# A change to a kernel

A Trainium2 kernel in raw Bass. Each change is traced through the code before it is run; then its result is given, and at the end why.

## The inputs

From the reference program:

~~~python
D_MODEL = 1024
BATCH = 1
SEQ = 512
DEPTH = 2
DEC_BATCH = 8
DEC_SEQ = 8
PAST_LEN = 4096
PAGE_SIZE = 128
HEAD_DIM = 64
H_A = 8
H_B = 8
H_C = D_MODEL // HEAD_DIM
D_A = H_A * HEAD_DIM
D_B = H_B * HEAD_DIM
D_C = H_C * HEAD_DIM
LORA_W = 64
LORA_A = 64
LORA_G = 128
RW_SPLITS = (D_A, 2 * D_A, 3 * D_A, 3 * D_A + LORA_W, 3 * D_A + LORA_W + LORA_A)
RW_COLS = 3 * D_A + LORA_W + LORA_A + LORA_G
FOX_COLS = 3 * D_B + H_B
EVEN_COLS = RW_COLS + FOX_COLS
ODD_COLS = 3 * D_C
D_FF = 4 * D_MODEL
DIL_PAIRS = ((128, 1), (512, 4), (2048, 16))
MAX_WINDOW = max(w for w, _ in DIL_PAIRS)
Q_BLOCK = 128
ROPE_THETA = 10000.0
NORM_EPS = 1e-6
LNX_EPS = 64e-5
ATTN_SCALE = HEAD_DIM ** -0.5
N_EVEN = (DEPTH + 1) // 2
N_ODD = DEPTH // 2
f32 = jnp.float32
kernel_name = "rwkv7_fox_dilated_hybrid_step"
~~~

The reference program's inputs, by name, type and shape:

~~~text
x_prompt: float32 [1, 512, 1024]
x_sample: float32 [8, 8, 1024]
cache_fox_k: float32 [1, 320, 128, 8, 64]
cache_fox_v: float32 [1, 320, 128, 8, 64]
cache_fox_logf: float32 [1, 320, 128, 8]
state_rwkv_wkv: float32 [1, 8, 8, 64, 64]
state_rwkv_shift: float32 [1, 8, 1792]
state_dil_k: float32 [1, 8, 2048, 16, 64]
state_dil_v: float32 [1, 8, 2048, 16, 64]
page_table: int32 [8, 32]
c_prompt: float32 [1, 1024]
c_sample: float32 [8, 1024]
ada_w: float32 [2, 2, 1024, 3072]
ada_b: float32 [2, 2, 3072]
norm_pre: float32 [2, 2, 1024]
norm_post: float32 [2, 2, 1024]
mlp_up: float32 [2, 1024, 4096]
mlp_down: float32 [2, 4096, 1024]
ev_w_in: float32 [1, 1024, 3336]
ev_w_out: float32 [1, 1024, 1024]
rw_mu: float32 [1, 1792]
rw_w0: float32 [1, 512]
rw_w2: float32 [1, 64, 512]
rw_a0: float32 [1, 512]
rw_a2: float32 [1, 64, 512]
rw_g2: float32 [1, 128, 512]
rw_k_k: float32 [1, 512]
rw_k_a: float32 [1, 512]
rw_r_k: float32 [1, 8, 64]
rw_lnx_w: float32 [1, 512]
rw_lnx_b: float32 [1, 512]
fox_b_f: float32 [1, 8]
od_w_in: float32 [1, 1024, 3072]
od_w_out: float32 [1, 1024, 1024]
~~~

## The kernel

This version passes the check below. Parts that the changes do not touch are left out, as marked.

~~~python
from contextlib import ExitStack
import numpy as np
import concourse.bass as bass
from concourse import mybir
P = 128
D = 1024
KC = D // P
NPR = 512
NSEQ, NNEW = 8, 8
NDEC = NSEQ * NNEW
TOK = NPR + NDEC
HALF = TOK // 2
NTILE = NPR // P
HD = 64
DA = 512
RWC, FXC, ODC = 14, 12, 24
RW_COLS = RWC * P
PAGES, PAGE = 32, 128
FF = 4096
DILT = 10
WIN = 2048
SCALE = HD ** -0.5
NEG = -1e30
NW = 4
# ... lines 25 to 29 left out
F16 = mybir.dt.float16
# ... lines 31 to 36 left out
def shape_constants():
# ... lines 38 to 103 left out
    def pack(d):
        at, n = {}, 0
# ... lines 106 to 109 left out
    pair = {}
# ... lines 111 to 120 left out
    def __init__(self, eng, sem, start=0):
        self.eng, self.sem, self.base, self.n = eng, sem, start, 0
# ... lines 123 to 130 left out
def build_trunk(nc, I, O):
    top = ExitStack()
    count = [0]
    live = []
    def sem(name):
        count[0] += 1
        live.append(nc.alloc_semaphore(name=f"{name}_{count[0]}"))
        return live[-1]
# ... lines 139 to 152 left out
    def sb(scope, name, shape, dt=F32):
        count[0] += 1
        return scope.enter_context(nc.sbuf_tensor(f"{name}_{count[0]}", shape, dt))
    bank = [top.enter_context(nc.psum_tensor(f"bank{i}", [P, 512], F32)) for i in range(8)]
# ... lines 157 to 162 left out
    wring = [sb(top, f"wring{i}", [P, KC, P]) for i in range(NW)]
    cst = sb(top, "cst", [P, width(at_c)])
    C = {k: cst[:, o:o + n] for k, (o, n) in at_c.items()}
    mod = sb(top, "mod", [P, 96, 9])
    vec = sb(top, "vec", [P, 106])
    abT = sb(top, "abT", [P, 96])
    omka = sb(top, "omka", [P, 4])
    std = sb(top, "std", [P, TOK])
    rstd = sb(top, "rstd", [P, TOK])
    scT = sb(top, "scT", [P, KC, 32])
    pt_sb = sb(top, "pt_sb", [1, NSEQ * PAGES], I32)
# ... lines 174 to 181 stand in the diff
    passed = sem("passed")
    def wait_apart(eng, s, value):
        eng.wait_ge(s, value)
        eng.sem_inc(passed, 1)
# ... lines 186 to 216 left out
    def load_weights(eng, k, lo, hi):
        view, _, parts = segs[k]
        def one(i, s):
            u = place(k, s)
            wait_apart(eng, w_free, i * BODY + (u + 1))
            dst = wring[u % NW][:, :, :]
            if k in ADA:
                dst = dst.rearrange("p (a b) n -> p a (b n)", a=2)
# ... lines 225 to 234 left out
    def conditioning(subs, modrow):
# ... lines 236 to 241 left out
        def unit(pe, sub, s, out):
            w = wait_weights(pe, ADA[sub], 0, s).rearrange("p (a b) n -> p a (b n)", a=2)
            for g in range(4):
                a, half = g % 2, g // 2
# ... lines 246 to 286 left out
    def load_and_turn(decay):
        with ExitStack() as sc:
# ... lines 289 to 301 left out
            turned, c_turned, v_turned, vec_out, x_out, sig_ok, silu_ok, sct_ok = (
                sem(n) for n in ("turned", "c_turned", "v_turned", "vec_out", "x_out", "sig_ok", "silu_ok", "sct_ok"))
# ... lines 304 to 306 left out
            def as_rows(name, n):
                a = I[name]
                names = "abcd"[:len(a.shape)]
                return a.rearrange(f"{' '.join(names)} -> ({' '.join(names)})").rearrange("(c p) -> c p", p=P)
            pgc = sb(sc, "pgc", [P, 6 * P])
            pg16 = sb(sc, "pg16", [P, 6 * P], F16)
# ... lines 313 to 320 stand in the diff
                    sp.dma_start(crow[0:1, :], I["c_prompt"]).then_inc(c_in, 16)
                    sp.dma_start(crow[1:9, :], I["c_sample"]).then_inc(c_in, 16)
                    sp.dma_start(cst[:, :], I["cst_common"]).then_inc(cst_in, 16)
                    sp.dma_start(xrow[:, 0:4, :], I["x_prompt"][0].rearrange("(t p) n -> p t n", p=P)).then_inc(x_in, 16)
                    sp.dma_start(xrow[0:NDEC, 4, :], I["x_sample"].rearrange("b t n -> (b t) n")).then_inc(x_in, 16)
                    load_weights(sp, ADA[0], 0, NW)
                    sp.dma_start(pgc[:, :], I["cst_pages"]).then_inc(pg_in, 16)
                    stream(sp, ADA[0])
                @block.tensor
                def _(pe):
# ... lines 331 to 358 left out
                    def turn_pages(g, heads):
# ... lines 360 to 367 left out
                        for h in heads:
                            for b in range(4):
                                rows = slice(32 * b, 32 * b + 32)
                                v = lfp[g][rows, :].rearrange("p (j h) -> p h j", h=8)
                                last = nc.tensor.matmul(bank[b][:, h * 64:(h + 1) * 64], v[:, h, :], C["pages"][rows, :], start=True, stop=True,
                                                        tile_position=(32 * b, 0))
# ... lines 374 to 455 left out
                        cond["copy"](dve, nc.vector.tensor_copy, 0, c)
# ... lines 457 to 481 left out
    def dec(ap):
        return ap.rearrange("p (b t) -> p b t", b=NSEQ)
# ... lines 484 to 495 left out
    def inverse(dve, std_ok, done):
        for h in range(2):
            cols = slice(h * HALF, (h + 1) * HALF)
# ... lines 499 to 508 left out
    def renorm(sub, add, whole=False, root_known=False):
        high, rest = split_views(yT)
# ... lines 511 to 582 left out
    def mixed_split():
        high, rest = split_views(hT)
# ... lines 585 to 597 left out
    def project_gated(k, rhs, sub, before=None, sp_last=None):
# ... lines 599 to 631 left out
    def project_split(k, rhs, copy_act, copy_dve, after_pe=None, after_act=None, after_dve=None, on_pool=None, on_sp=None, act_done=None, single=False, before=None,
                      unrolled=False, sp_last=None, between=None, load=None):
        high, rest = rhs
# ... lines 635 to 760 left out
        project_gated(k, split_views(hT), sub, before=mixed_split(), sp_last=sp_last)
    def scaled_copies(dst, scale=1 / WSCALE):
        return (lambda e, oc, ps: nc.scalar.mul(chunk_at(dst, oc, 0, HALF), ps[:, 0:HALF], scale),
                lambda e, oc, ps: nc.vector.tensor_scalar(chunk_at(dst, oc, HALF, TOK), ps[:, 0:HALF], scale, None, ALU.mult))
    def chunk_at(dst, oc, lo, hi):
        if isinstance(dst, tuple):
            first, last, n = dst
            dst, oc = (first, oc) if oc < n else (last, oc - n)
        return dst[:, ds(oc, 1), lo:hi].rearrange("p a n -> p (a n)")
    def mlp(up, down, sub):
        with ExitStack() as sc:
            uT = sb(sc, "uT", [P, FF // P, TOK])
            high, rest = split_views(uT)
# ... lines 774 to 799 left out
    def turn_rows(jobs, extra=None):
        turned, a_out, d_out = sem("row_turned"), sem("row_a"), sem("row_d")
        groups = []
        for src, c0, n, rows in jobs:
# ... lines 804 to 850 left out
    def attend_prompt(npairs, qT, kT, vrows, chunk0, bias_of, scope, S, PT, late_mask=None, out_room=None, on_sp=None, on_pool=None):
# ... lines 852 to 856 left out
        score_ok, add_ok, max_ok, exp_ok, inv_ok, dg_ok, pt_ok, ptc_ok, sum_ok, o_ok, oc_ok = (
            sem(n) for n in ("score_ok", "add_ok", "max_ok", "exp_ok", "inv_ok", "dg_ok", "pt_ok", "ptc_ok", "sum_ok", "o_ok", "oc_ok"))
        scale_ok = sem("scale_ok")
        scored = lambda U, h: bank[2 * (U % 2) + h]
        turned = lambda v: bank[4 + v % 2]
        mixed, total = bank[6], bank[7]
        with nc.Block() as block:
# ... lines 864 to 950 left out
            def _(act):
# ... lines 952 to 960 left out
                def copy_turned(U):
                    pr, qt = divmod(U, 4)
                    for h in range(2):
                        v = 2 * U + h
                        act.wait_ge(pt_ok, v + 1)
                        if qt == 0 and pr >= 2:
                            act.wait_ge(o_ok, pr - 1)
                        nc.scalar.copy(PT[pr % 2][:, h, qt:4 * qt + 1:3, :],
                                       turned(v)[:, 0:P * (qt + 1)].rearrange("p (t q) -> p t q", q=P)).then_inc(ptc_ok, 1)
# ... lines 970 to 978 left out
            def _(pool):
                for U in range(NU):
                    pr, qt = divmod(U, 4)
# ... lines 982 to 984 left out
                    if qt == 0 and pr:
                        pool.wait_ge(sum_ok, pr)
# ... lines 987 to 993 stand in the diff
        N = NSEQ * nu
        NT_ = NSEQ * nt
        NG = nu // SG
        NP = -(-NG // 2)
        lo_of = lambda p: 2 * SG * p
        hi_of = lambda p: min(2 * SG * (p + 1), nu)
        end_of = lambda p: nu + E if p == NP - 1 else hi_of(p)
# ... lines 1001 to 1015 stand in the diff
            psm = sb(sc, "psm", [P, 2, NP, W])
            csum = sb(sc, "csum", [P, 2, W])
# ... lines 1018 to 1030 stand in the diff
            def v_home(t):
                x = t - LAST
                if VR <= x < VR + KR:
# ... lines 1034 to 1040 left out
            def take_v(eng, t):
                x = t - LAST
                if VR <= x < VR + KR:
                    eng.wait_ge(kt_ok, (NT_ - KR + x - VR + 1) * TU)
                elif x >= VR + KR:
                    eng.wait_ge(v_used, used_up_to(t - VR - KR))
                elif t >= VR:
                    eng.wait_ge(v_used, used_up_to(t - VR))
                dst, landed, _ = v_home(t)
                load_v(eng, t, dst, landed)
            with nc.Block() as block:
                @block.sync
                def _(sp):
                    for t in range(KR, NT_):
                        sp.wait_ge(kt_ok, (t - KR + 1) * TU)
# ... lines 1056 to 1070 left out
                def _(pe):
                    def turn(n):
                        t, part = divmod(n, TU)
# ... lines 1074 to 1102 stand in the diff
                        st, o = ST[s % 2], mixed[s % 2]
                        if u0 % (2 * SG) == 0:
                            pe.wait_ge(exp_ok, s * NP + u0 // (2 * SG) + 1)
                        if u0 == 0:
                            if s >= 2:
                                pe.wait_ge(o_out, (s - 1) * E)
                            else:
                                pe.wait_ge(clear, 2)
                        for u in range(u0, u0 + SG):
                            n = s * nu + u
                            t, part = divmod(n, TU)
# ... lines 1114 to 1119 left out
                        last.then_inc(v_used, 1)
                        if u0 + SG == nu:
                            for e in range(E):
                                for j in range(4):
                                    nc.tensor.matmul(o[32 * j:32 * j + 16, 256 * e:256 * e + P], st[:, nu + e, 16 * j:16 * j + 16],
                                                     VNEW[:, 512 * e + j * P:512 * e + (j + 1) * P], start=False, stop=(e == E - 1),
                                                     skip_group_check=E > 1)
                            pe.wait_ge(csum_ok, s + 1)
                            for e in range(E):
# ... lines 1129 to 1132 left out
                            last.then_inc(o_ok, 1)
                    for i in range(slots):
                        if i < N:
                            turn(i)
                        n = i - LAG
                        if 0 <= n < N:
# ... lines 1139 to 1144 stand in the diff
                    pe.wait_ge(o_out, NSEQ * E)
                    for v in range(NSEQ * E):
                        last = nc.tensor.transpose(bank[v // 4][:, (v % 4) * P:(v % 4) * P + P], OD[:, v, :], ident)
# ... lines 1148 to 1167 stand in the diff
                                    exponent(s, p)
                            if r == 2:
                                for p in range(NP // 2, NP):
# ... lines 1171 to 1192 stand in the diff
                    def new_part(s):
                        new = ST[s % 2][:, nu:nu + E, :].rearrange("p e c -> p (e c)")
                        nc.vector.memset(new[NDEC:P, :], NEG).then_inc(clear, 1)
                        dve.wait_ge(new_ok, s + 1)
                        nc.vector.tensor_tensor(new[0:NDEC, :].rearrange("p (h q) -> p h q", q=8), bank[4][0:NDEC, 0:W].rearrange("p (h q) -> p h q", q=8),
                                                new_bias_of(s), ALU.add).then_inc(new_out, 1)
                        dve.wait_ge(pmx_ok, (s + 1) * NP)
                        nc.vector.tensor_reduce(cmx[:, s % 2, :], pmx[:, s % 2, :, :].rearrange("p t c -> p c t"), AX.X, ALU.max).then_inc(cmx_ok, 1)
                        dve.wait_ge(new_out, s + 1)
# ... lines 1202 to 1204 left out
                    def less(s, p):
                        dve.wait_ge(amx_ok, s + 1)
                        v = ST[s % 2][:, lo_of(p):end_of(p), :].rearrange("p (t e) c -> p t (e c)", e=E)
                        nc.vector.tensor_tensor(v, v, amx[:, s % 2, :].unsqueeze(1).to_broadcast([P, (end_of(p) - lo_of(p)) // E, W]),
                                                ALU.subtract).then_inc(sub_ok, 1)
                    def part_sum(s, p):
# ... lines 1211 to 1213 left out
                        nc.vector.tensor_reduce(psm[:, s % 2, p, :].rearrange("p (e c) -> p e c", e=E),
                                                ST[s % 2][:, lo_of(p):end_of(p), :].rearrange("p (t e) c -> p e c t", e=E), AX.X, ALU.add).then_inc(psm_ok, 1)
                        if p == NP - 1:
                            dve.wait_ge(psm_ok, (s + 1) * NP)
                            if s >= 2:
                                dve.wait_ge(o_ok, s - 1)
                            nc.vector.tensor_reduce(csum[:, s % 2, :], psm[:, s % 2, :, :].rearrange("p t c -> p c t"), AX.X, ALU.add).then_inc(csum_ok, 1)
                    def normalise(s):
                        o = mixed[s % 2][:, :].rearrange("p (e c) -> p e c", c=256)
                        dve.wait_ge(o_ok, s + 1)
                        nc.vector.reciprocal(ainv[:, s % 2, :], o[:, 0:E, P]).then_inc(inv_ok, 1)
                        dve.wait_ge(inv_ok, s + 1)
                        for e in range(E):
                            nc.vector.tensor_scalar(OD[:, s * E + e, :], o[:, e, 0:P], ainv[:, s % 2, e:e + 1], None, ALU.mult).then_inc(o_out, 1)
# ... lines 1228 to 1241 stand in the diff
                                    less(s, p)
                            if r == 1:
                                for p in range(NP // 2, NP):
# ... lines 1245 to 1248 left out
                        if n >= 0 and n % nu == nu - 1:
                            normalise(n // nu)
                    dve.wait_ge(back_ok, 1)
                    for vb in range(2 * E):
                        nb = 4 // E
                        for half_ in range(E):
                            for hp in range(2):
                                c, col = chunk0 + 4 * half_, NPR + vb * nb * 8
                                src = bank[vb][64 * hp:64 * hp + 64, :].rearrange("d (b e j r) -> d e j b r", b=nb, e=E, j=4)[:, half_, :, :, 8 * hp:8 * hp + 8]
                                dst = yT[64 * hp:64 * hp + 64, c:c + 4, col:col + nb * 8].rearrange("d j (b q) -> d j b q", b=nb)
# ... lines 1259 to 1286 stand in the diff
            lfrows = sb(outer, "lfrows", [P, 5, 8])
            krows = sb(outer, "krows", [P, 5, 512])
            vT = sb(outer, "vT", [P, 4, TOK])
# ... lines 1290 to 1294 left out
            def load_page(cache):
                src = I[cache][0].rearrange("n p h d -> n p (h d)")
                def load(eng, n, dst, done):
                    for a in range(2):
                        page = eng.value_load(pt_sb[0:1, 2 * n + a:2 * n + a + 1], min_val=0, max_val=319)
                        eng.dma_start(dst[a:P:2, :], src[ds(page, 1), :, :].rearrange("a (p e) n -> (a p) (e n)", e=2)).then_inc(done, 16)
                return load
            load_k, load_v = load_page("cache_fox_k"), load_page("cache_fox_v")
# ... lines 1303 to 1308 left out
            def first_values(pool):
                for t in range(2):
                    load_v(pool, t, V_home[t], v_first[t])
            with ExitStack() as sc:
                qkT = sb(sc, "qkT", [P, 8, TOK])
                vrows = sb(sc, "vrows", [P, 5, 512])
                lf = std[0:8, :]
                t1, t2 = hT[0:8, 0, :], hT[0:8, 1, :]
                ncum = rstd[0:8, 0:NPR]
                minus = flat(hT)[0:8, 2 * TOK:2 * TOK + 8 * P].rearrange("p (h n) -> p h n", h=8)
# ... lines 1319 to 1325 stand in the diff
                        for h in range(2):
                            last = nc.tensor.matmul(bank[4 + h][0:8, 0:HALF], wf[:, k, :], hT[:, k, h * HALF:(h + 1) * HALF],
                                                    start=(k == 0), stop=(k == KC - 1))
                    last.then_inc(f_mm, 1)
                def f_sum(dve, done):
                    dve.wait_ge(f_mm, 1)
                    for h in range(2):
                        nc.vector.tensor_scalar(lf[:, h * HALF:(h + 1) * HALF], bank[4 + h][0:8, 0:HALF], bf_sb[:, 0:1], None, ALU.add).then_inc(z_ok, 1)
# ... lines 1334 to 1344 left out
                def f_scan(dve, done):
                    dve.wait_ge(z_ok, 3)
                    dve.wait_ge(e_ok, 3)
                    nc.vector.tensor_tensor(lf[:, :], t1[:, :], t2[:, :], ALU.subtract).then_inc(f_d, 1)
                    dve.wait_ge(f_d, 1)
                    nc.vector.tensor_tensor_scan(ncum[:, :], C["ones"][0:8, 0:1].to_broadcast([8, NPR]), lf[:, 0:NPR], 0.0, ALU.mult, ALU.add).then_inc(f_d, 1)
# ... lines 1351 to 1383 left out
                def act_extra(act):
                    nc.scalar.copy(split_views(hT)[0], split_views(yT)[0]).then_inc(moved, 1)
                def dve_extra(dve, a_out):
                    nc.vector.tensor_copy(split_views(hT)[1], split_views(yT)[1]).then_inc(moved, 1)
                    dve.wait_ge(a_out, 3)
                    nc.vector.tensor_copy(VNEW[0:NDEC, :], vrows[0:NDEC, 4, :]).then_inc(new_c, 1)
# ... lines 1390 to 1393 left out
                    nc.vector.tensor_tensor(nbias[:, :, :, :].rearrange("p b h q -> p b h q"),
                                            bank[5][0:NDEC, 0:8].unsqueeze(1).unsqueeze(3).to_broadcast([NDEC, NSEQ, 8, 8]),
                                            C["mask_new"][0:NDEC, :].rearrange("p (b q) -> p b q", b=NSEQ).unsqueeze(2).to_broadcast([NDEC, NSEQ, 8, 8]),
                                            ALU.add).then_inc(new_c, 1)
# ... lines 1398 to 1405 left out
                    store_tiles(sp, lfrows, O["fox_logf_p"], O["fox_logf_s"])
                turn_rows([(vT, 0, 4, lambda t: vrows[:, t, :]), (qkT, 4, 4, lambda t: krows[:, t, :])], {"pe": pe_extra, "dve": dve_extra, "act": act_extra, "sp": stores})
# ... lines 1408 to 1417 stand in the diff
            p = sb(sc, "p", [P, RWC, TOK])
# ... lines 1419 to 1424 stand in the diff
            early = sc.enter_context(ExitStack())
            later = sb(sc, "later", [P, 2048])
# ... lines 1427 to 1430 left out
            shT = sb(sc, "shT", [P, RWC, NSEQ])
# ... lines 1432 to 1437 left out
            dif, lerp, lst = sem("dif"), sem("lerp"), flat(bonus)[0:9, 0:RW_COLS]
            ends = sb(early, "ends", [P, RWC, 9])
            shrow = e[:, :, :, :].rearrange("p a b c -> p (a b c)")[0:NSEQ, 2 * TOK:2 * TOK + RW_COLS]
            dd = e[:, :, :, :].rearrange("p a b c -> p (a b) c")
            diff = lambda c: (d[:, c, :] if c < 12 else dd[:, c - 12, :])
            st_dif = Steps(nc.vector, dif)
# ... lines 1444 to 1449 stand in the diff
                    last = nc.tensor.transpose(bank[4][:, 8 * c:8 * c + 8], shrow[:, c * P:(c + 1) * P], ident[0:8, 0:8])
                last.then_inc(sh_t, 1)
# ... lines 1452 to 1457 left out
            def mix(dve, c):
# ... lines 1459 to 1467 left out
                nc.vector.scalar_tensor_tensor(pc, dc, vec[:, V_MU + c:V_MU + c + 1], pc, ALU.mult, ALU.add).then_inc(lerp, 1)
# ... lines 1469 to 1486 left out
            def copy_ends(act):
                for g in range(4):
                    n = 512 if g < 3 else 256
                    act.wait_ge(l_t, g + 1)
                    nc.scalar.copy(lst[:, g * 512:g * 512 + n], bank[4 + g][0:9, 0:n]).then_inc(l_o, 1)
# ... lines 1492 to 1498 left out
            halves = [(c, h, slice(h * HALF, (h + 1) * HALF)) for c in range(4) for h in range(2)]
            with nc.Block() as block:
# ... lines 1501 to 1508 left out
                def _(pe):
                    def lora_job(j):
                        kind, c = jobs[j]
                        pe.wait_ge(lo, j + 1)
                        r = slice(0, 64) if kind == 0 else slice(64, 128) if kind == 1 else slice(0, 128)
                        w = (lora, lora, g2)[kind][r, c * P:(c + 1) * P]
                        src = (tw, p[64:128, 12, :], tg)[kind]
# ... lines 1516 to 1521 stand in the diff
                        lora_job(j)
                        if j in group_behind:
                            cond["group"](pe, 1, group_behind[j])
                        if j == 3:
                            pe.wait_ge(kk2, 1)
                            for i, (c, h, cols) in enumerate(halves):
                                if i >= 2:
                                    pe.wait_ge(n1, i - 1)
                                nc.tensor.matmul(bank[6 + h][:, 0:HALF], C["blockones"], e[:, c, 0, cols], start=True, stop=True).then_inc(s1, 1)
# ... lines 1531 to 1537 left out
                    for i, (c, h, cols) in enumerate(halves):
                        if i >= 4:
                            pe.wait_ge(b_o, i - 3)
                        nc.tensor.matmul(bank[i % 4][:, 0:HALF], C["blockones"], bonus[:, c, cols], start=True, stop=True).then_inc(bs, 1)
# ... lines 1542 to 1545 left out
                def _(act):
                    def lora_out(j):
                        kind, c = jobs[j]
                        act.wait_ge(lm, j + 1)
                        for h in range(2):
                            ps, cols = bank[2 * (j % 2) + h][:, 0:HALF], slice(h * HALF, (h + 1) * HALF)
# ... lines 1552 to 1649 left out
            rr, ro, uu, uo, hh, ho, pm_ok, pm_o, e_ok, e_o, s_ok, s_o, y_ok, y_o, c_ok, o_ok = (
# ... lines 1651 to 1655 left out
            with nc.Block() as block:
# ... lines 1657 to 1660 left out
                def _(pe):
# ... lines 1662 to 1669 left out
                    def matrices(t):
                        for half in range(2):
# ... lines 1672 to 1676 left out
                            for pr in (2 * half, 2 * half + 1):
                                for j, v in enumerate((kdT, bdT)):
                                    for q, hp in ((0, 0), (1, 1), (0, 1), (1, 0)):
                                        if q in chunks(t):
                                            at = 256 * (pr % 2) + 128 * j
# ... lines 1682 to 1963 left out
            with nc.Block() as block:
# ... lines 1965 to 1971 left out
                def _(pe):
# ... lines 1973 to 1992 left out
                    for j in range(4):
                        for b in (2 * j, 2 * j + 1):
                            for a in range(4):
                                at = (b % 2) * 256 + a * 64
# ... lines 1997 to 2093 left out
                def _(dve):
# ... lines 2095 to 2098 left out
                    def spread(pr, m):
                        src = row[0:NDEC, 0, :] if m == 0 else nU
# ... lines 2101 to 2171 left out
                    for c in range(4):
                        nc.vector.tensor_scalar(y[:, c, new], y[:, c, new], vec[:, V_LW + c:V_LW + c + 1], vec[:, V_LB + c:V_LB + c + 1],
                                                ALU.mult, ALU.add).then_inc(scaled, 1)
                    dve.wait_ge(scaled, 9)
                    nc.vector.tensor_tensor(y[:, :, new], y[:, :, new], bonus[:, :, new], ALU.add).then_inc(plus, 1)
# ... lines 2177 to 2179 left out
            late.close()
            recycling(project_mixed)(EVOUT, 0, all_stored)
    def dilated():
# ... lines 2183 to 2189 stand in the diff
            K_home = [flat(vT)[:, i * 1024:(i + 1) * 1024] for i in range(4)]
            k_in = [sem(f"k_in{i}") for i in range(4)]
            oc_in = sem("oc_in")
            def load_tile(name):
                src = I[name][0].rearrange("b w h d -> b w (h d)")
                early = src.rearrange("b (g r) n -> b g r n", r=16)
                def load(eng, n, dst, done):
                    seq, tile = divmod(n, DILT)
# ... lines 2198 to 2201 left out
                    eng.dma_start(dst[:, :], a).then_inc(done, 16)
                return load
            load_k, load_v = load_tile("state_dil_k"), load_tile("state_dil_v")
            def first_reads(sp):
                for t in range(4):
                    load_k(sp, t, K_home[t], k_in[t])
                all_stored(sp)
            def load_consts(sp):
                sp.dma_start(odd_consts[:, :], I["cst_odd"]).then_inc(oc_in, 16)
            with ExitStack() as sc:
# ... lines 2212 to 2218 stand in the diff
                        load_weights(sp, k, s, s + 1)
                    load_weights(sp, ODOUT, 0, NW)
# ... lines 2221 to 2271 left out
                def stores(sp, a_out, d_out):
# ... lines 2273 to 2275 left out
                    store(sp, O["dil_v_s"], VNEW[0:NDEC, :])
# ... lines 2277 to 2280 left out
                turn_rows([(vT, 0, 8, lambda t: vrows[:, t, :] if t < NTILE else VNEW), (qkT, 8, 8, lambda t: krows[:, t, :] if t < NTILE else vrows[:, t, :])],
                          {"pe": lambda pe: cond["turn"](pe, 3), "act": lambda act: None, "dve": lambda dve, a_out: cond["finish"](dve, 3), "sp": stores})
                spare = flat(hT)
# ... lines 2284 to 2291 stand in the diff
        with ExitStack() as sc:
            rows = sb(sc, "orows", [P, 5, D])
            out = O["y_prompt"].rearrange("(t p) n -> p t n", p=P)
            with nc.Block() as block:
                @block.scalar
                def _(act):
                    roots(act, bank[4:6], std1)
                    for c in range(KC):
                        act.wait_ge(turned, c + 1)
                        nc.scalar.copy(rows[:, 0:NTILE, c * P:(c + 1) * P], bank[c % 2][:, :].rearrange("p (t n) -> p t n", t=NTILE)).then_inc(row_a, 1)
                        nc.scalar.copy(rows[0:NDEC, NTILE, c * P:(c + 1) * P], bank[2 + c % 2][0:NDEC, 0:P]).then_inc(smp_a, 1)
# ... lines 2303 to 2318 left out
                def _(sp):
                    for c in range(2, KC + 1, 2):
                        cols = slice((c - 2) * P, c * P)
# ... lines 2322 to 2326 left out
    with top:
        with ExitStack() as even:
            decay = sb(even, "decay", [P, NSEQ, 8, PAGES])
# ... lines 2330 to 2365 left out
~~~

## The check

Each version is built for the chip and then run in the instruction-level simulator with its race detector on. The run must end, and the outputs must be finite and agree with the reference within bounds. A version can fail by a data race, a semaphore race, a deadlock, NaN or inf, wrong values, a read of memory that it has not written, or a refusal by the build. The simulator fills memory that was never written with NaN and refuses most reads of bytes that still belong to an earlier tile.

## Change 1, to the kernel above

~~~diff
--- before.py
+++ after.py
@@ -174,8 +174,6 @@
     pt_col = sb(top, "pt_col", [P, 2], I32)
     bf_sb = sb(top, "bf_sb", [8, 1])
     wf = sb(top, "wf", [P, KC, 8])
-    lora = sb(top, "lora", [P, DA])
-    g2 = sb(top, "g2", [P, DA])
     ident = C["ident"]
     V_MU, V_W0, V_A0, V_KK, V_KA, V_RK, V_LW, V_LB, V_PRE, V_POST = 0, 14, 18, 22, 26, 30, 34, 38, 42, 74
     eps_rms, one_col, eps_lnx, tiny = (C["small"][:, j:j + 1] for j in range(4))
@@ -313,8 +311,7 @@
             small = [(prow[o:o + n, :], as_rows(name, n)) for name, o, n in rows]
             small += [(abrow[:, :], as_rows("ada_b", 96)), (pt_sb[:, :], I["page_table"].rearrange("(o b) p -> o (b p)", o=1)),
                       (bf_sb[:, :], I["fox_b_f"].rearrange("o h -> h o")),
-                      (wf[:, :, :], I["ev_w_in"][0].rearrange("(k p) n -> p k n", p=P)[:, :, RW_COLS + 1536:RW_COLS + 1544]),
-                      (lora[0:64, :], I["rw_w2"][0]), (lora[64:128, :], I["rw_a2"][0]), (g2[:, :], I["rw_g2"][0])]
+                      (wf[:, :, :], I["ev_w_in"][0].rearrange("(k p) n -> p k n", p=P)[:, :, RW_COLS + 1536:RW_COLS + 1544])]
             with nc.Block() as block:
                 @block.sync
                 def _(sp):
@@ -987,7 +984,6 @@
                     for h in range(2):
                         nc.gpsimd.tensor_scalar(DG[h][:, qt, :], ident, rinv[:, U % SR, h:h + 1], None, ALU.mult).then_inc(dg_ok, 1)
     def attend_past(nt, E, TU, KR, VR, LEAD, chunk0, Q, KNEW, VNEW, load_k, load_v, bias_of, new_bias_of, K_home, k_in, V_home=(), v_first=(), LANDED=16):
-        QB, QH, QL = Q
         SG = 4
         nu = nt * TU
         W = 64 * E
@@ -1001,15 +997,17 @@
         NB = 4
         LAG = 2
         VLAG = nu + LEAD
+        BACK = LAG + 1
         turned = [bank[i] for i in (0, 1, 6)]
-        scored = [bank[2], bank[3]]
+        scored = [bank[2][:, 256 * i:256 * i + 256] for i in range(2)]
+        backed = [bank[3][:, 256 * i:256 * i + 256] for i in range(2)]
         mixed = [bank[5], bank[7]]
         NT = len(turned)
         with ExitStack() as sc:
             K = K_home
             V = list(V_home) + [sb(sc, f"vslot{i}", [P, 512 * TU]) for i in range(len(V_home), VR)]
-            KH = [sb(sc, f"KH{i}", [P, 512], F16) for i in range(NB)]
-            KL = [sb(sc, f"KL{i}", [P, 512], F16) for i in range(NB)]
+            KT = [sb(sc, f"KT{i}", [P, 512]) for i in range(NB)]
+            SQ = [sb(sc, f"SQ{i}", [P, 256]) for i in range(2)]
             ST = [sb(sc, f"ST{i}", [P, nu + E, 64]) for i in range(2)]
             pmx = sb(sc, "pmx", [P, 2, NP, W])
             cmx, amx = (sb(sc, n, [P, 2, W]) for n in ("cmx", "amx"))
@@ -1018,13 +1016,19 @@
             ainv = sb(sc, "ainv", [P, 2, E])
             OD = sb(sc, "OD", [P, NSEQ * E, P])
             v_in = list(v_first) + [sem(f"v_in{i}") for i in range(len(v_first), VR)]
-            kt_ok, hi_out, lo_out, sc_ok, sc_out, new_ok, new_out, v_used, o_ok, o_out = (
-                sem(n) for n in ("kt_ok", "hi_out", "lo_out", "sc_ok", "sc_out", "new_ok", "new_out", "v_used", "o_ok", "o_out"))
+            kt_ok, kt_a, kt_d, sc_ok, sq_out, bk_ok, sc_out, new_ok, new_out, v_used, o_ok, o_out = (
+                sem(n) for n in ("kt_ok", "kt_a", "kt_d", "sc_ok", "sq_out", "bk_ok", "sc_out", "new_ok", "new_out", "v_used", "o_ok", "o_out"))
             pmx_ok, cmx_ok, amx_ok, sub_ok, exp_ok, psm_ok, csum_ok, inv_ok, clear, back_ok, back_out = (
                 sem(n) for n in ("pmx_ok", "cmx_ok", "amx_ok", "sub_ok", "exp_ok", "psm_ok", "csum_ok", "inv_ok", "clear", "back_ok", "back_out"))
             slots = N + VLAG
             LAST = NT_ - nt
             assert NT_ % KR == 0 and nt >= VR
+            by_dve = lambda n: n % NB == 1
+            def wait_copied(eng, n):
+                if by_dve(n):
+                    eng.wait_ge(kt_d, n // NB + 1)
+                else:
+                    eng.wait_ge(kt_a, n // NB * (NB - 1) + max(n % NB, 1))
             def used_up_to(t):
                 return ((t + 1) * TU + SG - 1) // SG
             late = {x: sem(f"v_late{x}") for x in range(VR + KR, nt) if x % 2 == 1}
@@ -1074,29 +1078,36 @@
                         b = turned[n % NT]
                         pe.wait_ge(k_in[t % KR], LANDED * (t // KR + 1))
                         if n >= NT:
-                            pe.wait_ge(lo_out, n - NT + 1)
+                            wait_copied(pe, n - NT)
                         for j in range(4):
                             last = nc.tensor.transpose(b[:, j * P:(j + 1) * P], K[t % KR][:, 512 * part + j * P:512 * part + (j + 1) * P], ident)
                         last.then_inc(kt_ok, 1)
                     def products(n):
-                        v, i, g = n // nu * E + n % E, n % NB, n // SG
-                        pe.wait_ge(lo_out, n + 1)
+                        i, g, pair, even = n % NB, n // SG, n % SG // 2, n % 2 == 0
+                        wait_copied(pe, n)
                         if n % SG == 0 and g >= 2:
-                            pe.wait_ge(sc_out, g - 1)
+                            pe.wait_ge(sq_out, g - 1)
                         for j in range(4):
-                            o = scored[g % 2][:, (n % SG) * 64 + 16 * j:(n % SG) * 64 + 16 * j + 16]
-                            jc = slice(j * P, (j + 1) * P)
-                            nc.tensor.matmul(o, KH[i][:, jc], QH[:, v, j, :], start=True, stop=False)
-                            nc.tensor.matmul(o, KH[i][:, jc], QL[:, v, j, :], start=False, stop=False)
-                            last = nc.tensor.matmul(o, KL[i][:, jc], QH[:, v, j, :], start=False, stop=True)
+                            last = nc.tensor.matmul(scored[g % 2][32 * j:32 * j + 32, pair * P:(pair + 1) * P], Q[:, n // nu * 2 + n % 2, j, :],
+                                                    KT[i][:, j * P:(j + 1) * P], start=even, stop=not even, tile_position=(0, 32 * j),
+                                                    skip_group_check=True)
                         last.then_inc(sc_ok, 1)
+                    def turn_back(g):
+                        pe.wait_ge(sq_out, g + 1)
+                        if g >= 2:
+                            pe.wait_ge(sc_out, 2 * g - 2)
+                        for pair in range(2):
+                            cols = slice(pair * P, (pair + 1) * P)
+                            last = nc.tensor.transpose(backed[g % 2][:, cols], SQ[g % 2][:, cols], ident)
+                        last.then_inc(bk_ok, 1)
                     def new_scores(s):
                         if s:
                             pe.wait_ge(new_out, s)
                         for e in range(E):
                             for j in range(4):
-                                last = nc.tensor.matmul(bank[4][0:NDEC, 64 * e + 16 * j:64 * e + 16 * j + 16], KNEW[:, j + 4 * e, :],
-                                                        QB[:, s * E + e, j, :], start=True, stop=True)
+                                last = nc.tensor.matmul(bank[4][0:NDEC, 64 * e + 16 * j:64 * e + 16 * j + 16].rearrange("p (h q) -> p h q", h=2),
+                                                        KNEW[:, j + 4 * e, :], Q[:, s * 2 + e, j, :].rearrange("p (h b q) -> p h b q", h=2, b=2)[:, :, e, :],
+                                                        start=True, stop=True)
                         last.then_inc(new_ok, 1)
                     def values(m):
                         s, u0 = divmod(m * SG, nu)
@@ -1139,6 +1150,9 @@
                             products(n)
                             if n % nu == nu - 1:
                                 new_scores(n // nu)
+                        n = i - BACK
+                        if 0 <= n < N and n % SG == SG - 1:
+                            turn_back(n // SG)
                         n = i - VLAG
                         if n >= 0 and n % SG == SG - 1:
                             values(n // SG)
@@ -1148,20 +1162,28 @@
                     last.then_inc(back_ok, 1)
                 @block.scalar
                 def _(act):
-                    def high(n):
+                    def take_turned(n):
                         i = n % NB
                         act.wait_ge(kt_ok, n + 1)
                         if n >= NB:
                             act.wait_ge(sc_ok, n - NB + 1)
-                        nc.scalar.copy(KH[i][:, :], turned[n % NT][:, :]).then_inc(hi_out, 1)
+                        nc.scalar.copy(KT[i][:, :], turned[n % NT][:, :]).then_inc(kt_a, 1)
+                    def take_scores(g):
+                        act.wait_ge(sc_ok, (g + 1) * SG)
+                        if g >= 2:
+                            act.wait_ge(bk_ok, g - 1)
+                        nc.scalar.copy(SQ[g % 2][:, :], scored[g % 2]).then_inc(sq_out, 1)
                     def exponent(s, p):
                         st = ST[s % 2]
                         act.wait_ge(sub_ok, s * NP + p + 1)
                         nc.scalar.activation(st[:, lo_of(p):end_of(p), :], st[:, lo_of(p):end_of(p), :], ACT.Exp).then_inc(exp_ok, 1)
                     for i in range(slots):
-                        if i < N:
-                            high(i)
-                        s, r = divmod(i - LAG - nu, nu)
+                        if i < N and not by_dve(i):
+                            take_turned(i)
+                        n = i - LAG
+                        if 0 <= n < N and n % SG == SG - 1:
+                            take_scores(n // SG)
+                        s, r = divmod(i - BACK - nu, nu)
                         if 0 <= s < NSEQ:
                             if r == 1:
                                 for p in range(NP // 2):
@@ -1171,22 +1193,25 @@
                                     exponent(s, p)
                 @block.vector
                 def _(dve):
-                    def low(n):
+                    def take_turned(n):
                         i = n % NB
-                        dve.wait_ge(hi_out, n + 1)
-                        nc.vector.tensor_tensor(KL[i][:, :], turned[n % NT][:, :], KH[i][:, :], ALU.subtract).then_inc(lo_out, 1)
+                        dve.wait_ge(kt_ok, n + 1)
+                        if n >= NB:
+                            dve.wait_ge(sc_ok, n - NB + 1)
+                        nc.vector.tensor_copy(KT[i][:, :], turned[n % NT][:, :]).then_inc(kt_d, 1)
                     def half(g):
                         s, gs = divmod(g, NG)
                         if gs == 0 and s >= 2:
                             dve.wait_ge(o_ok, s - 1)
-                        dve.wait_ge(sc_ok, (g + 1) * SG)
+                        dve.wait_ge(bk_ok, g + 1)
                         u0 = gs * SG
-                        view = lambda x: x.rearrange("p (t h q) -> p t h q", t=SG // E, q=8)
-                        nc.vector.tensor_tensor(view(ST[s % 2][:, u0:u0 + SG, :].rearrange("p t c -> p (t c)")), view(scored[g % 2][:, 0:64 * SG]),
-                                                bias_of(s, u0 // E, SG // E), ALU.add).then_inc(sc_out, 1)
+                        for b in range(2):
+                            nc.vector.tensor_tensor(ST[s % 2][:, u0 + b:u0 + SG:2, :].rearrange("p a (h q) -> p a h q", q=8),
+                                                    backed[g % 2].rearrange("p (a h b q) -> p a h b q", a=2, b=2, q=8)[:, :, :, b, :],
+                                                    bias_of(s, u0, b), ALU.add).then_inc(sc_out, 1)
                         if gs % 2 == 1 or gs == NG - 1:
                             p = gs // 2
-                            dve.wait_ge(sc_out, g + 1)
+                            dve.wait_ge(sc_out, 2 * g + 2)
                             nc.vector.tensor_reduce(pmx[:, s % 2, p, :].rearrange("p (e c) -> p e c", e=E),
                                                     ST[s % 2][:, lo_of(p):hi_of(p), :].rearrange("p (t e) c -> p e c t", e=E),
                                                     AX.X, ALU.max).then_inc(pmx_ok, 1)
@@ -1228,14 +1253,14 @@
                     for o in mixed:
                         nc.vector.memset(o[:, :], 1.0).then_inc(clear, 1)
                     for i in range(slots + 1):
-                        if i < N:
-                            low(i)
-                        n = i - LAG
+                        if i < N and by_dve(i):
+                            take_turned(i)
+                        n = i - BACK
                         if 0 <= n < N and n % SG == SG - 1:
                             half(n // SG)
                             if n % nu == nu - 1:
                                 new_part(n // nu)
-                        s, r = divmod(i - LAG - nu, nu)
+                        s, r = divmod(i - BACK - nu, nu)
                         if 0 <= s < NSEQ:
                             if r == 0:
                                 for p in range(NP // 2):
@@ -1259,28 +1284,22 @@
                                 nc.vector.tensor_copy(dst, src).then_inc(back_out, 1)
                     dve.wait_ge(back_out, 4 * E * E)
     def query_steps(Q, src, halves):
-        dst, high, rest = Q
-        zero, qb_ok = sem("zero"), sem("qb_ok")
+        zero, q_ok = sem("zero"), sem("q_ok")
         def on_dve(dve):
-            n = 0
-            nc.vector.memset(dst[:, :, :, :], 0.0).then_inc(zero, 1)
+            nc.vector.memset(Q[:, :, :, :], 0.0).then_inc(zero, 1)
             dve.wait_ge(zero, 1)
-            for half in range(halves):
+            for b in range(2):
                 for j in range(4):
                     for hp in range(2):
                         r = slice(64 * hp, 64 * hp + 64)
-                        n += 1
-                        nc.vector.tensor_scalar(dst[r, half::halves, j, 8 * hp:8 * hp + 8], dec(src[r, 4 * half + j, NPR:TOK]), SCALE, None,
-                                                ALU.mult).then_inc(qb_ok, 1)
-            dve.wait_ge(qb_ok, n)
-            nc.vector.tensor_copy(high[:, :, :, :], dst[:, :, :, :]).then_inc(qb_ok, 1)
-            dve.wait_ge(qb_ok, n + 1)
-            nc.vector.tensor_tensor(rest[:, :, :, :], dst[:, :, :, :], high[:, :, :, :], ALU.subtract).then_inc(qb_ok, 1)
-            dve.wait_ge(qb_ok, n + 2)
+                        at = 16 * hp + 8 * b
+                        nc.vector.tensor_scalar(Q[r, b::2, j, at:at + 8], dec(src[r, (4 * b if halves == 2 else 0) + j, NPR:TOK]), SCALE, None,
+                                                ALU.mult).then_inc(q_ok, 1)
+            dve.wait_ge(q_ok, 16)
         return on_dve
     def fox(decay):
         with ExitStack() as outer:
-            QB, QH, QL = [sb(outer, n, [P, NSEQ, 4, 16], dt) for n, dt in (("QB", F32), ("QH", F16), ("QL", F16))]
+            Q = sb(outer, "Q", [P, 2 * NSEQ, 4, 32])
             KNEW = sb(outer, "KNEW", [P, 4, NDEC])
             VNEW = sb(outer, "VNEW", [P, 512])
             nbias = sb(outer, "nbias", [NDEC, NSEQ, 8, 8])
@@ -1319,7 +1338,7 @@
                 NB = sb(sc, "NB", [P, 8, NPR])
                 f_mm, z_ok, e_ok, f_d, nb_mm, nb_out, knew = (sem(n) for n in ("f_mm", "z_ok", "e_ok", "f_d", "nb_mm", "nb_out", "knew"))
                 first = renorm(0, False, whole=True, root_known=True)
-                steps = query_steps((QB, QH, QL), qkT, 1)
+                steps = query_steps(Q, qkT, 1)
                 def f_pe(pe, act_out, dve_out):
                     first["whole"](pe)
                     for k in range(KC):
@@ -1408,10 +1427,9 @@
                 attend_prompt(4, qkT[:, 0:4, :], qkT[:, 4:8, :], vrows, 4, lambda h, n: NB[:, h, 0:n], sc,
                               [sb(sc, f"S{i}", [P, 2, NPR]) for i in range(3)], [sb(sc, f"PT{i}", [P, 2, 13, P]) for i in range(2)], C["causal"],
                               on_sp=first_reads, on_pool=first_values)
-            def bias_of(vs, t0, n):
-                v = decay[:, vs, :, t0:t0 + n].rearrange("p h t -> p t h")
-                return v.unsqueeze(3).to_broadcast([P, n, 8, 8])
-            attend_past(PAGES // 2, 1, 2, 4, 8, 2, 4, (QB, QH, QL), KNEW, VNEW, load_k, load_v, bias_of,
+            def bias_of(vs, u0, b):
+                return decay[:, vs, :, u0 + b:u0 + 4:2].rearrange("p h a -> p a h").unsqueeze(3).to_broadcast([P, 2, 8, 8])
+            attend_past(PAGES // 2, 1, 2, 4, 8, 2, 4, Q, KNEW, VNEW, load_k, load_v, bias_of,
                         lambda s: nbias[:, s, :, :], K_home, k_in, V_home, v_first, LANDED=32)
     def rwkv():
         with ExitStack() as sc:
@@ -1419,6 +1437,9 @@
             d = sb(sc, "d", [P, 12, TOK])
             e = sb(sc, "e", [P, 4, 2, TOK])
             bonus = sb(sc, "bonus", [P, 4, TOK])
+            lora = sb(sc, "lora", [P, DA])
+            g2 = sb(sc, "g2", [P, DA])
+            lora_in = sem("lora_in")
             rc = sb(sc, "rc", [P, width(at_rw)])
             R = {k: rc[:, o:o + n] for k, (o, n) in at_rw.items()}
             S = [sb(sc, f"S{i}", [P, 4, 64]) for i in range(2)]
@@ -1444,6 +1465,9 @@
             def read_shift(sp):
                 sp.dma_start(shrow, I["state_rwkv_shift"][0]).then_inc(sh_in, 16)
                 sp.dma_start(rc[:, :], I["cst_rwkv"]).then_inc(rc_in, 16)
+                sp.dma_start(lora[0:64, :], I["rw_w2"][0]).then_inc(lora_in, 16)
+                sp.dma_start(lora[64:128, :], I["rw_a2"][0]).then_inc(lora_in, 16)
+                sp.dma_start(g2[:, :], I["rw_g2"][0]).then_inc(lora_in, 16)
             def turn_shift(pe, act_out, dve_out):
                 pe.wait_ge(sh_in, 16)
                 for c in range(RWC):
@@ -1516,6 +1540,7 @@
                         for h in range(2):
                             last = nc.tensor.matmul(bank[2 * (j % 2) + h][:, 0:HALF], w, src[:, h * HALF:(h + 1) * HALF], start=True, stop=True)
                         last.then_inc(lm, 1)
+                    pe.wait_ge(lora_in, 48)
                     pe.wait_ge(th, 2)
                     group_behind = {1: 0, 5: 1, 7: 2, 9: 3, 11: 4}
                     for j in range(12):
@@ -2183,7 +2208,7 @@
         with ExitStack() as outer:
             odd_consts = sb(outer, "odd_consts", [P, width(at_od)])
             R = {k: odd_consts[:, o:o + n] for k, (o, n) in at_od.items()}
-            QB, QH, QL = [sb(outer, n, [P, 2 * NSEQ, 4, 16], dt) for n, dt in (("QBd", F32), ("QHd", F16), ("QLd", F16))]
+            Q = sb(outer, "Qd", [P, 2 * NSEQ, 4, 32])
             KNEW = sb(outer, "KNEWd", [P, 8, NDEC])
             VNEW = sb(outer, "VNEWd", [P, D])
             vT = sb(outer, "vTd", [P, 8, TOK])
@@ -2212,7 +2237,7 @@
                 qkT = sb(sc, "qkTd", [P, 16, TOK])
                 cond = conditioning([3], [flat(hT)[:, 2 * TOK:2 * TOK + 12 * P]])
                 sw_ok, sin_ok, cos_ok, rot, nw = (sem(n) for n in ("sw_ok", "sin_ok", "cos_ok", "rot", "new_rows"))
-                steps = query_steps((QB, QH, QL), qkT, 2)
+                steps = query_steps(Q, qkT, 2)
                 def load_both(sp):
                     rest = sorted([(place(ODIN, s), ODIN, s) for s in range(NW, ODC)] + [(place(ADA[3], s), ADA[3], s) for s in range(24)])
                     for _, k, s in rest:
@@ -2284,8 +2309,8 @@
                 S = [spare[:, 3584:4608].rearrange("p (h n) -> p h n", h=2)] + [sb(sc, f"Sd{i}", [P, 2, NPR]) for i in range(2)]
                 PT = [spare[:, 0:26 * P].rearrange("p (h t q) -> p h t q", h=2, t=13), sb(sc, "PTd", [P, 2, 13, P])]
                 attend_prompt(8, qkT[:, 0:8, :], qkT[:, 8:16, :], vrows, 0, lambda h, n: R["lc_prompt"][:, NPR - n:NPR], sc, S, PT, out_room=all_stored, on_sp=first_reads)
-            attend_past(DILT, 2, 2, 4, 8, 0, 0, (QB, QH, QL), KNEW, VNEW, load_k, load_v,
-                        lambda s, t0, n: R["lc_past"].rearrange("p (t q) -> p t q", t=DILT)[:, t0:t0 + n, :].unsqueeze(2).to_broadcast([P, n, 16, 8]),
+            attend_past(DILT, 2, 2, 4, 8, 0, 0, Q, KNEW, VNEW, load_k, load_v,
+                        lambda s, u0, b: R["lc_past"].rearrange("p (t q) -> p t q", t=DILT)[:, u0 // 2:u0 // 2 + 2, :].unsqueeze(2).to_broadcast([P, 2, 8, 8]),
                         lambda s: R["lc_new"][0:NDEC, 8 * s:8 * s + 8].unsqueeze(1).to_broadcast([NDEC, 16, 8]), K_home, k_in)
     def add_and_store():
         std1, inv1, scaled, added, turned, row_a, smp_a = (sem(n) for n in ("std1", "inv1", "scaled", "added", "turned", "row_a", "smp_a"))
~~~

### Trace

1. Hunks in order.
   - `lora`, `g2` leave the top scope and their three entries leave `small`.
   - `attend_past`: `Q` becomes one tensor. `BACK = LAG + 1 = 3`; `scored` becomes two halves of `bank[2]`, `backed` two halves of `bank[3]`. F16 `KH`/`KL` become fp32 `KT` (4 slots), and `SQ` (2 slots) is new.
   - Semaphores: `kt_a`, `kt_d`, `sq_out`, `bk_ok` replace `hi_out`, `lo_out`; `by_dve` and `wait_copied` are new.
   - PE: `turn`, `products`, `new_scores` are altered, `turn_back` is new and called at `i - BACK`.
   - ACT: `take_turned`, `take_scores`; exponents move from `i - LAG - nu` to `i - BACK - nu`.
   - DVE: `take_turned`; `half` reads `backed` in two instructions; `half` and `less` move to `BACK`.
   - `query_steps`, the `Q` allocations in `fox` and `dilated`, and both `bias_of` functions are rewritten.
   - `rwkv`: `lora`, `g2`, `lora_in`, three DMAs and one PE wait.

2. Moved LoRA weights. The writers are three `sp.dma_start(...).then_inc(lora_in, 16)` lines in `read_shift`; the reader is `lora_job` on PE, behind `pe.wait_ge(lora_in, 48)`. The Trainium skill's DMA page says only the full 16 of each DMA means its data has landed; 48 needs all three in full. Rows 0:64, 64:128 and all of `g2` cover every slice `r`. Closed.

3. Copied-tile counts. `by_dve(n)` holds for n = 1, 5, 9. ACT takes 0, 2, 3, 4, 6, 7, so `kt_a` runs 1, 2, 3, 4, 5, 6. `wait_copied` asks for n=0: 0+1=1; n=2: 2; n=3: 3; n=4: 3+1=4; n=6: 5. n=1 asks `kt_d` 1, n=5 asks 2, and in `dilated` the last DVE tile n=157 asks 40. These match. Reuse of `KT[i]` waits `sc_ok >= n - 3`, which is products(n-4) complete. Closed.

4. Products. Stationary `Q[:, v, j, :]` is [128, 32], moving `KT` is [128, 128], and the output is partitions 32j to 32j+31 by 128 columns at tile position (0, 32j). All are fp32, and the PSUM output starts at its column tile as the Trainium skill's TensorE page asks. Does `start=even` destroy a neighbouring pair? Bits of the whole bank and quadrant are cleared, but each pair is start, then accumulate, with no other group opened between: n=0,1, then n=2,3. Finished data stays. Odd n adds zeros into the even rows, since `Q` is zeroed and filled only at `16*hp + 8*b` for index `b::2`. Right.

5. Layout after the turn. Row 32j+16hp+8b+q becomes column pair*128+32j+16hp+8b+q of `backed`. The view `"p (a h b q)"` with a=2, b=2, q=8 leaves h=8=2j+hp. The destination `ST[..., u0+b:u0+4:2, :]` is [P, 2, 64]. In `fox` the decay columns are u0+b and u0+b+2; in `dilated`, u//2 gives tiles u0//2 and u0//2+1, and parity picks the head half through `4*b + j`. `new_scores` picks column block e out of index `s*2+e`, with 16 columns in and out. Values and shapes agree.

6. `bank[2]` and `bank[3]`. Does PE write one half while another engine reads the other? products(4) writes `scored[1]` with no wait on `sq_out`, since g=1; take_scores(0) reads `scored[0]` once `sc_ok` reaches 4. products(4) needs `kt_a >= 4`, raised by ACT at slot 4, before its take_scores at slot 5. So a PE write and an ACT read of one bank, all quadrants, are unordered. The bytes are disjoint; the Trainium skill's PSUM page says that such an overlap collides on the chip whether or not the columns are disjoint. `bank[3]` is alike: turn_back(g) waits only `sc_out >= 2g-2`. This is a possible bank conflict, depending on overlap and on how it is checked.

7. The slot schedule, first in `fox`: LEAD=2, TU=2, nt=16, nu=32, VLAG=34. values(0) is called by PE at i-34=3, so i=37. exponent(0, 0) runs on ACT at i-3-32=1, so i=36. ACT slot 36 begins with take_turned(36), needing `kt_ok` 37, which PE raised in slot 36. PE in slot 37 can then wait for it safely.

8. The same in `dilated`: `attend_past(DILT, 2, 2, 4, 8, 0, 0, Q, ...` gives nt=10, E=2, LEAD=0, nu=20, NG=5, NP=3, and `VLAG = nu + LEAD` = 20. PE calls values(0) when `n = i - VLAG` is 3, so i=23. In it, u0=0, so `pe.wait_ge(exp_ok, s * NP + u0 // (2 * SG) + 1)` asks for `exp_ok >= 1`. The only increments of that semaphore printed are in `exponent`, called on ACT at r == 1 for p in range(NP//2)=range(1), so exponent(0, 0) is first. With BACK=3, `divmod(i - BACK - nu, nu)` gives r=1 at i=24, one slot later than before.

9. What does ACT do before it reaches that exponent? Slot 24 starts with `if i < N and not by_dve(i): take_turned(i)`. N = 8*20 = 160, and 24 % 4 = 0, so it is ACT's tile. It executes `act.wait_ge(kt_ok, 25)`. The twenty-fifth `kt_ok` comes from turn(24), which PE issues at slot 24, after slot 23 ends. PE is held in slot 23 at `exp_ok >= 1`, with `kt_ok` at 24.

10. Can anything else release it? `exp_ok` is raised only by ACT and `kt_ok` only by PE's `turn`. DVE at slot 23 has r=0 and can supply `sub_ok`, but the exponent itself sits behind ACT's wait. Both queues take their waits in program order. The old counts closed: with LAG=2, r=1 fell at i=23, and `high(23)` needed only `kt_ok` 24, which PE raises before values(0). So the cycle PE slot 23 → exponent(0, 0) → ACT take_turned(24) → turn(24) → PE slot 24 is new, and holds on every schedule.

11. Space: `KT` at 8 KiB replaces `KH` plus `KL` at 8 KiB; `SQ` adds 2 KiB; `Q` in `fox` grows from 4 to 8 KiB; the top scope loses 4 KiB. `fox` grows by about 2 KiB; the total cannot be formed from the printed lines.

12. Weighing. The layouts, accumulation flags and copy counts agree. Shared halves of banks 2 and 3 leave a possible conflict in the earlier layer, though on disjoint bytes. The cycle in the dilated layer is certain: the pipeline gained one slot of delay while `VLAG` with LEAD=0 did not. The forecast is that the run stops with PE and ACT waiting on each other, with a bank conflict as the alternative.

Verdict before the run: it deadlocks (chance of passing: 4 in 100).

### Result

The version failed with a data race.

~~~text
PsumBankConflict: PSUM bank conflict (core 0): Activation READ(bank2) and the earlier PE WRITE(bank2) both use PSUM bank 2, partitions 0-31, and nothing orders them: the earlier instruction is PE instruction #1145 and engine Activation is only synchronized with PE instructions through #1140.
Prior Instruction I-9901 :  PE Matmult wait:S[kt_a_177]>=4 out=[dt.float32@bank2_set+256:[[512, 32], [1, 128]]] in=[dt.float32@KT0_155_set:[[512, 128], [1, 128]], dt.float32@Q_73_set:[[2048, 128], [1, 32]]] start_tensor_calc=True stop_tensor_calc=False tile_size=(128, 32) tile_position=(0, 0) 
Current Instruction I-14422 : ACT TensorCopy wait:S[sc_ok_179]>=4 out=[dt.float32@SQ0_159_set:[[256, 128], [1, 256]]] in=[dt.float32@bank2_set:[[512, 128], [1, 256]]]  update:S[sq_out_180]++1
~~~

## Trying a fix

Step 6 found it: PE's products(4) writes `bank2_set+256` on `kt_a` >= 4, while ACT's take_scores(0) reads bank 2 on `sc_ok` >= 4. Both shared banks need their previous reader finished. Steps 8 to 10 name the dilated cycle, which this error preceded; one LEAD slot breaks it.

~~~diff
--- before.py
+++ after.py
@@ -1086,6 +1086,6 @@
                         i, g, pair, even = n % NB, n // SG, n % SG // 2, n % 2 == 0
                         wait_copied(pe, n)
-                        if n % SG == 0 and g >= 2:
-                            pe.wait_ge(sq_out, g - 1)
+                        if n % SG == 0 and g:
+                            pe.wait_ge(sq_out, g)
                         for j in range(4):
                             last = nc.tensor.matmul(scored[g % 2][32 * j:32 * j + 32, pair * P:(pair + 1) * P], Q[:, n // nu * 2 + n % 2, j, :],
@@ -1095,6 +1095,6 @@
                     def turn_back(g):
                         pe.wait_ge(sq_out, g + 1)
-                        if g >= 2:
-                            pe.wait_ge(sc_out, 2 * g - 2)
+                        if g:
+                            pe.wait_ge(sc_out, 2 * g)
                         for pair in range(2):
                             cols = slice(pair * P, (pair + 1) * P)
@@ -2310,5 +2310,5 @@
                 PT = [spare[:, 0:26 * P].rearrange("p (h t q) -> p h t q", h=2, t=13), sb(sc, "PTd", [P, 2, 13, P])]
                 attend_prompt(8, qkT[:, 0:8, :], qkT[:, 8:16, :], vrows, 0, lambda h, n: R["lc_prompt"][:, NPR - n:NPR], sc, S, PT, out_room=all_stored, on_sp=first_reads)
-            attend_past(DILT, 2, 2, 4, 8, 0, 0, Q, KNEW, VNEW, load_k, load_v,
+            attend_past(DILT, 2, 2, 4, 8, 1, 0, Q, KNEW, VNEW, load_k, load_v,
                         lambda s, u0, b: R["lc_past"].rearrange("p (t q) -> p t q", t=DILT)[:, u0 // 2:u0 // 2 + 2, :].unsqueeze(2).to_broadcast([P, 2, 8, 8]),
                         lambda s: R["lc_new"][0:NDEC, 8 * s:8 * s + 8].unsqueeze(1).to_broadcast([NDEC, 16, 8]), K_home, k_in)
~~~

Group g of products, at PE slot 4g+2, now follows ACT's copy at slot 4g+1; turn_back(g), at slot 4g+6, follows DVE's adds at slot 4g+2. Neither wait points forward. In `dilated`, values(0) moves to slot 24, after turn(24), so ACT can reach exponent(0, 0). No space or semaphore is added. The risk lies in left-out Pool and load code that may depend on LEAD, and in faults the race hid. Chance of passing: 80 in 100.

The patched version passed the check.

The pass confirms the three edits together; the patched version was not run on a chip. It cures the conflict: each write to bank 2 or 3 now follows that bank's previous reader. It gives up the overlap between the halves, so the two-half layout no longer buys concurrency. The LEAD edit was not tested alone, so the run does not prove it necessary; `VLAG = nu + LEAD` is another place for that slot.

## Why change 1 failed

The check's rule is that two engines using one PSUM bank and quadrant need an order, whichever columns they touch. Before the change, `scored = [bank[2], bank[3]]` gave each group a whole bank, so waiting for the reader of group g-2 was enough. A run on a chip can go wrong too: as step 6 notes, a TensorE write and a ScalarE read that overlap in one bank and quadrant collide there, disjoint columns or not.

The trace in hindsight. Step 6 found the exact pair, then graded it "a possible bank conflict, depending on overlap", and step 12 set it below the deadlock. The assumption left untested was that timing decides. The check reports two accesses when "nothing orders them", and step 6 had already shown that no wait orders them, so the report was certain. It falls in `fox`, which step 12 itself calls the earlier layer; the message's `Q_73` carries fox's name, not `Qd`.

The cycle in steps 8 to 10 recounts correctly, but no run reported it: the conflict stopped the first run, and the patch changed LEAD before the next. In the patched version `values(0)` of `dilated` falls in slot 24, after `turn(24)`, so PE no longer blocks the turn that ACT waits for.

The bank 3 remark in step 6 also holds, though no run reported it: in the failing version `turn_back(1)` has no `sc_out` wait while `half(0)` may still read.

To carry over. When double buffers move into halves of one PSUM bank, check that each write is ordered, directly or through other waits, after the other half's reader on another engine as well, unless the two use different quadrants; an unordered pair of engines on one bank and quadrant is a certain report here, and one met in an earlier layer outranks a later deadlock.
